# A change to a kernel

A Trainium2 kernel in Tile for eight cores. Each change is traced through the code before it is run; then its result is given, and at the end why.

## The inputs

From the reference program:

~~~python
D_MODEL = 1024
BATCH = 1
SEQ = 1024
DEPTH = 1
EPS = 1e-6
A_HEAD_DIM = 64
A_HEADS_PER_GROUP = 4
A_GROUPS = ((128, 1), (512, 4), (2048, 16))
A_HEADS = A_HEADS_PER_GROUP * len(A_GROUPS)
A_WIDTH = A_HEADS * A_HEAD_DIM
A_OUT = A_HEADS_PER_GROUP * A_HEAD_DIM
A_ROT_DIM = A_HEAD_DIM // 4
A_ROPE_THETA = 500000.0
B_HEADS = 8
B_NOPE = 64
B_ROPE = 32
B_QK = B_NOPE + B_ROPE
B_V = 64
B_Q_RANK = 512
B_KV_RANK = 256
B_ROPE_THETA = 10000.0
B_BLOCK = 128
B_OUT = B_HEADS * B_V
D_FF = 4 * D_MODEL
IN_A = 3 * A_WIDTH
IN_B = B_Q_RANK + B_KV_RANK + B_ROPE
IN_G = 2 * D_MODEL
IN_TOTAL = IN_A + IN_B + IN_G
kernel_name = "hybrid_dilated_swa_mla_block"
_drawn_inputs = setup_float32
def setup_float32(seed: int = 0) -> dict:
    key = jax.random.key(0)
    ks = jax.random.split(key, 18)
    f = jnp.float32
    def w(k, shape):
        return jax.random.normal(k, shape, f) * (shape[0] ** -0.5)
    def gain(k, n):
        return 1.0 + 0.05 * jax.random.normal(k, (n,), f)
    return {
        "x": jax.random.normal(ks[0], (BATCH, SEQ, D_MODEL), f),
        "norm_mix_pre": gain(ks[1], D_MODEL),
        "w_in": w(ks[2], (D_MODEL, IN_TOTAL)),
        "b_gate": 0.02 * jax.random.normal(ks[3], (IN_G,), f),
        "mla_q_norm": gain(ks[4], B_Q_RANK),
        "mla_w_uq": w(ks[5], (B_Q_RANK, B_HEADS * B_QK)),
        "mla_kv_norm": gain(ks[6], B_KV_RANK),
        "mla_w_ukv": w(ks[7], (B_KV_RANK, B_HEADS * (B_NOPE + B_V))),
        "w_o_a": w(ks[8], (A_OUT, D_MODEL)),
        "w_o_b": w(ks[9], (B_OUT, D_MODEL)),
        "w_out": w(ks[10], (D_MODEL, D_MODEL)),
        "norm_mix_post": gain(ks[11], D_MODEL),
        "norm_mlp_pre": gain(ks[12], D_MODEL),
        "w_ff1": w(ks[13], (D_MODEL, D_FF)),
        "w_ff2": w(ks[14], (D_FF, D_MODEL)),
        "norm_mlp_post": gain(ks[15], D_MODEL),
    }
def setup_float32(seed=0):
    import zlib
    import numpy as np
    out = dict(_drawn_inputs(seed))
    spreads = {}
    factors = {'b_gate': 8.0}
    for name, (base, spread) in spreads.items():
        noise = np.random.default_rng([zlib.crc32(name.encode()), seed]).standard_normal(out[name].shape)
        drawn = base * np.exp(spread * noise) if base else spread * noise
        out[name] = __import__('jax').numpy.asarray(drawn.astype(out[name].dtype))
    for name, factor in factors.items():
        out[name] = (out[name] * factor).astype(out[name].dtype)
    return out
def setup_inputs():
    return {k: jnp.asarray(v).astype(jnp.bfloat16) for k, v in setup_float32(0).items()}
~~~

## The kernel

This version passes the check below. Lines that stand in the diff are not repeated here, as marked.

~~~python
import ml_dtypes
import numpy as np
from contextlib import ExitStack
import concourse.bass as bass
import concourse.tile as tile
from concourse import mybir
from concourse.kernels.custom_comms.operand import DstId, remote_transfer
from concourse.libnrt import PhysicalAddress, get_dma_mask_from_physical, logical_to_physical_core_id
from concourse.masks import make_identity
F32 = mybir.dt.float32
BF16 = mybir.dt.bfloat16
ACT = mybir.ActivationFunctionType
ALU = mybir.AluOpType
AX = mybir.AxisListType
P = 128
NC = 8
EPS = 1e-6
ALL = ("core_a", "core_b", "hbm")
NEG = -1.0e30
GROUPS = [list(range(NC))]
WIN = (0, 24, 56, 80)
def input_shard_spec() -> dict[str, tuple]:
    return {
        "mla_w_uq": (None, ALL),
        "mla_w_ukv": (None, ALL),
        "w_ff1": (None, "hbm"),
        "w_ff2": ("hbm", None),
    }
def _tables():
    tok = np.arange(1024, dtype=np.float64)
    fa = 500000.0 ** (-(np.arange(8) * 2.0 / 16))
    fb = 10000.0 ** (-(np.arange(16) * 2.0 / 32))
    aa = (tok[:, None].astype(np.float32) * fa.astype(np.float32)[None]).astype(np.float64)
    ab = (tok[:, None].astype(np.float32) * fb.astype(np.float32)[None]).astype(np.float64)
    cs = np.concatenate(
        [np.cos(aa), np.sin(aa), 0.125 * np.cos(aa), 0.125 * np.sin(aa), np.cos(ab), np.sin(ab)], axis=1
    )
    cs = cs.reshape(128, 8, 64).transpose(1, 0, 2).astype(np.float32)
    order = (np.arange(128)[None, :] * 8 + np.arange(8)[:, None]).reshape(-1)
    sc = 96.0 ** -0.5
    ct = np.cos(ab[order]).T * sc
    st = np.sin(ab[order]).T * sc
    qt = np.concatenate([ct, ct, st, st], axis=0)
    masks = np.zeros((8, 128, 2176), np.float32)
    i = np.arange(128)
    r = np.arange(8)
    for c in range(8):
        t = 8 * i + c
        m0 = np.full((128, 8, 48), NEG)
        for j in range(4):
            ks = 8 * (WIN[j] + np.arange(48))[None, :] + r[:, None]
            tq = t[32 * j : 32 * j + 32]
            m0[32 * j : 32 * j + 32] = np.where(np.abs(tq[:, None, None] - ks[None]) <= 64, 0.0, NEG)
        masks[c, :, 0:384] = m0.reshape(128, 384)
        sub = 2 * i + c // 4
        k1 = 2 * i[:, None] + np.arange(2)[None, :]
        masks[c, :, 384:640] = np.where(np.abs(sub[:, None, None] - k1.T[None]) <= 64, 0.0, NEG).reshape(128, 256)
        same = np.where((i[:, None] % 2) == (i[None, :] % 2), 0.0, NEG)
        masks[c, :, 640:768] = same
        k0 = 8 * i[:, None] + r[None, :]
        masks[c, :, 768:1792] = np.where(np.abs(k0[:, :, None] - t[None, None, :]) <= 64, 0.0, NEG).reshape(128, 1024)
        masks[c, :, 1792:2048] = np.where(np.abs(k1[:, :, None] - sub[None, None, :]) <= 64, 0.0, NEG).reshape(128, 256)
        masks[c, :, 2048:2176] = same
    return cs, qt.astype(ml_dtypes.bfloat16), masks.astype(ml_dtypes.bfloat16)
def kernel(tc: tile.TileContext, ins: dict, outs: list) -> None:
    nc = tc.nc
    cs_np, qt_np, mk_np = _tables()
    cs_d = nc.inline_tensor(cs_np, name="rope_rows")
    qt_d = nc.inline_tensor(qt_np, name="rope_cols")
    mk_d = nc.inline_tensor(mk_np, name="band_masks")
    with ExitStack() as es:
        const = es.enter_context(tc.sbuf_pool(name="const", bufs=1))
        wp = es.enter_context(tc.sbuf_pool(name="wp", bufs=7))
        mm = es.enter_context(tc.psum_pool(name="mm", bufs=4))
        big = es.enter_context(tc.psum_pool(name="big", bufs=2))
        at = const
        def mm_tile(shape, dt=F32):
            return mm.tile(shape, dt, name="mm", tag="mm")
        def big_tile():
            return big.tile([P, 1024], F32, name="big", tag="big")
        def bc(ap, shape):
            return ap.to_broadcast(shape)
# ... lines 83 to 163 stand in the diff
        nc.vector.memset(send_k[64:65, :, :], 1.0)
        send_v = at.tile([P, 8, 65], BF16, name="send_v")
        nc.vector.memset(send_v[:, :, 64:65], 1.0)
        kT = at.tile([97, 1024], BF16, name="kT")
        nc.vector.memset(kT[96:97, :], 1.0)
        k2a = at.tile([65, 4, P], BF16, name="k2a")
        nc.vector.memset(k2a[64:65, :, :], 1.0)
        v2 = at.tile([P, 4, 65], BF16, name="v2")
        nc.vector.memset(v2[:, :, 64:65], 1.0)
        vb = at.tile([P, 8, 65], BF16, name="vb")
        nc.vector.memset(vb[:, :, 64:65], 1.0)
        mhalf = const.tile([P, 1], F32, name="mhalf")
        nc.vector.memset(mhalf[:], -0.5)
        mone = const.tile([P, 1], F32, name="mone")
        nc.vector.memset(mone[:], -1.0)
        junk = const.tile([P, 1024], BF16, name="junk")
        def mean_sq(src, n, name, acc=None, scale=None):
            s = acc if acc is not None else const.tile([P, 1], F32, name=name)[:]
            w = src.shape[-1]
            nc.scalar.activation(junk[:, 0:w], src, ACT.Square, scale=n**-0.5 if scale is None else scale, accum_out=s)
            return s
        def rpow(ms, name, power=-0.5):
            r = const.tile([P, 1], F32, name=name)
            t = const.tile([P, 1], F32, name=name + "_t")
            nc.gpsimd.tensor_scalar(t[:], ms, EPS, None, ALU.add)
            nc.gpsimd.tensor_tensor(r[:], t[:], (mhalf if power == -0.5 else mone)[:], ALU.pow)
            return r
        r = rpow(mean_sq(x_sb[:], 1024.0, "ssq_x"), "rx")
        xs = const.tile([P, 1024], BF16, name="xs")
        nc.vector.tensor_scalar(xs[:], x_sb[:], r[:], None, ALU.mult)
        pT = mm_tile([P, 8, P], BF16)
        for k in range(8):
# ... lines 196 to 206 stand in the diff
            x4 = src.rearrange("p h (two f) -> p h two f", two=2)
            cc = bc(cs[:, c_off : c_off + half].unsqueeze(1).unsqueeze(1), [P, heads, 2, half])
            ss = bc(cs[:, s_off : s_off + half].unsqueeze(1).unsqueeze(1), [P, heads, 2, half])
            n = heads * 2 * half
            t1 = rt1[:, 0:n].rearrange("p (h two f) -> p h two f", two=2, f=half)
            t2 = rt2[:, 0:n].rearrange("p (h two f) -> p h two f", two=2, f=half)
            nc.vector.tensor_tensor(t1, x4, cc, ALU.mult)
            nc.vector.tensor_tensor(t2, x4, ss, ALU.mult)
            nc.vector.tensor_tensor(dst[:, :, 0:half], t1[:, :, 0, :], t2[:, :, 1, :], ALU.subtract)
            nc.vector.tensor_tensor(dst[:, :, half : 2 * half], t1[:, :, 1, :], t2[:, :, 0, :], ALU.add)
        ps = proj(w_kv, 288)
        r = rpow(mean_sq(ps[:, 0:256], 256.0, "ssq_kv"), "rkv")
        kvc = at.tile([P, 288], BF16, name="kvc")
        rope(kvc[:, 256:288].unsqueeze(1), ps[:, 256:288].unsqueeze(1), 1, 16, 32, 48)
        nc.vector.tensor_scalar(kvc[:, 0:256], ps[:, 0:256], r[:], None, ALU.mult)
        pT = mm_tile([P, 8, P], BF16)
        for k in range(2):
            nc.tensor.transpose(pT[:, k, :], kvc[:, 128 * k : 128 * k + 128], ident[:])
        nc.tensor.transpose(pT[64:96, 2, :], kvc[:, 256:288], ident[:])
        nc.vector.tensor_copy(send_l[:, 4:6, :], pT[:, 0:2, :])
        nc.vector.tensor_copy(send_l[64:96, 6, :], pT[64:96, 2, :])
        ps = proj(w_qc, 512)
        r = rpow(mean_sq(ps[:], 512.0, "ssq_q"), "rq")
        qc = at.tile([P, 512], BF16, name="qc")
        nc.vector.tensor_scalar(qc[:], ps[:], r[:], None, ALU.mult)
# ... lines 232 to 319 stand in the diff
        ot = at.tile([64, 8, P], BF16, name="ot")
        nc.vector.tensor_copy(ot[:], pT[:])
        og = at.tile([64, 8, P], BF16, name="og")
# ... lines 323 to 335 stand in the diff
        v1a = at.tile([P, 2, 4, 65], BF16, name="v1a")
        nc.vector.tensor_copy(v1a[:], ev_v[:].rearrange("p (r c) h e -> p r c h e", c=4)[:, :, bass.ds(c4, 1), 4:8, :].squeeze(2))
        mx = at.tile([P, 4], F32, name="mx")
        nm = at.tile([P, 4], BF16, name="nm")
        sj = at.tile([P, 2, 2, 384], BF16, name="sj")
        for h in range(4):
            sp = big_tile()
            for j in range(4):
                nc.tensor.matmul(sp[32 * j : 32 * j + 32, 0:384], lhsT=qa[0:64, h, 32 * j : 32 * j + 32], rhs=ev_k[0:64, :, h, WIN[j] : WIN[j] + 48], start=True, stop=True)
            nc.tensor.matmul(sp[:, 512:768], lhsT=qa[0:64, 4 + h, :], rhs=k1a[0:64, :, h, :], start=True, stop=True)
            nc.tensor.matmul(sp[:, 768:896], lhsT=qa[0:64, 8 + h, :], rhs=k2a[0:64, h, :], start=True, stop=True)
            nc.vector.tensor_tensor_reduce(
                sj[:, h % 2, :, :],
                sp[:].rearrange("p (b f) -> p b f", b=2)[:, :, 0:384],
# ... lines 350 to 365 stand in the diff
                lo, hi = 4 * b, min(4 * b + 4, 11)
                w = (hi - lo) * P
                ps = mm_tile([P, 512])
                for t in range(lo, hi):
# ... lines 370 to 403 stand in the diff
        mixT = at.tile([P, 8, P], BF16, name="mixT")
        for b in range(2):
            ps = mm_tile([P, 4, P])
            for m in range(4):
# ... lines 408 to 415 stand in the diff
        yg = const.tile([P, 1024], F32, name="yg", tag="t8_1")
        h1 = const.tile([P, 1024], BF16, name="h1")
        nc.vector.tensor_scalar(g_mp[:], g_mp[:], 0.5, None, ALU.mult)
        for n in range(2):
            sl = slice(512 * n, 512 * n + 512)
            for k in range(8):
                nc.tensor.matmul(py[:, sl], lhsT=mixT[:, k, :], rhs=w_out[k // 4][:, k % 4, sl], start=(k == 0), stop=(k == 7))
            mean_sq(py[:, sl], 4096.0, "", acc=ssy[:, n : n + 1])
            nc.vector.tensor_tensor(yg[:, sl], py[:, sl], g_mp[:, sl], ALU.mult)
        sy = const.tile([P, 1], F32, name="sy")
        nc.gpsimd.tensor_tensor(sy[:], ssy[:, 0:1], ssy[:, 1:2], ALU.add)
        ry = rpow(sy[:], "ry")
        nc.vector.scalar_tensor_tensor(h1[:], yg[:], ry[:], x_sb[:], ALU.mult, ALU.add)
        rh2 = rpow(mean_sq(h1[:], 1024.0, "ssq_h"), "rh2", power=-1.0)
        rh2s = const.tile([P, 1], F32, name="rh2s")
        nc.gpsimd.tensor_scalar(rh2s[:], rh2[:], 1.0 / 32.0, None, ALU.mult)
        pT = mm_tile([P, 8, P], BF16)
        for k in range(8):
            nc.tensor.transpose(pT[:, k, :], h1[:, k::8], ident[:])
        hT = const.tile([P, 8, P], BF16, name="hT")
        nc.vector.tensor_tensor(hT[:], pT[:], bc(g_fpre[:].unsqueeze(2), [P, 8, P]), ALU.mult)
        def pair_send(cc, sem, dst, src):
            for arm in tc.SwitchCoreId([mybir.EngineType.Pool], n=128):
                to = logical_to_physical_core_id(arm.logical ^ 1, 0, trn_type="TRN2")
                pa = PhysicalAddress.from_phys(to)
                cc.remote_dma_fused(
                    [
                        remote_transfer(
                            dst_ids=[DstId(rid=pa.rid, pnc=pa.pnc)],
                            dma_engine_mask=get_dma_mask_from_physical(arm.pa.phys, to),
                            remote_sem=sem.sem,
                            src=src,
                            dst=dst,
                        )
                    ]
                )
        hP = const.tile([P, 8, P], BF16, name="hP")
        fP = const.tile([P, 1024], BF16, name="fP")
        fS = const.tile([P, 1024], BF16, name="fS")
        ffa = const.tile([P, 2, 16, P], BF16, name="ffa", tag="t8_0")
        ff = [ffa[:, s, :, :] for s in range(2)]
        def ff1(s, j, src):
            ps = mm_tile([P, 4, P])
            for m in range(4):
                for k in range(8):
                    nc.tensor.matmul(ps[:, m, :], lhsT=w_f1[j][:, k, P * m : P * m + P], rhs=src[:, k, :], start=(k == 0), stop=(k == 7))
            rl_ = const.tile([P, 4, P], BF16, name="relu", tag="relu", bufs=2)
# ... lines 463 to 469 stand in the diff
            for j in (0, 1):
                ff1(0, j, hT)
            for j in (0, 1):
                ff1(1, j, hP)
            for j in (2, 3):
                ff1(1, j, hP)
            for j in (2, 3):
                ff1(0, j, hT)
            pp = big_tile()
            for n in range(2):
                sl = slice(512 * n, 512 * n + 512)
                for m in range(16):
                    nc.tensor.matmul(pp[:, sl], lhsT=ff[1][:, m, :], rhs=w_f2[m // 4][:, m % 4, sl], start=(m == 0), stop=(m == 15))
                if n == 0:
                    nc.vector.tensor_copy(fS[:, sl], pp[:, sl])
                else:
                    nc.scalar.activation(fS[:, sl], pp[:, sl], ACT.Copy)
            pair_send(cc, cc.sems[1], fP[:], fS[:])
            cc.wait_inc(cc.sems[1], 16, acquire=[fP[:]], expected_ns=3000)
        pf = big_tile()
        ssf = const.tile([P, 2], F32, name="ssf")
        fg = yg
        for n in range(2):
            sl = slice(512 * n, 512 * n + 512)
            for m in range(16):
                nc.tensor.matmul(pf[:, sl], lhsT=ff[0][:, m, :], rhs=w_f2[m // 4][:, m % 4, sl], start=(m == 0), stop=False)
            nc.tensor.matmul(pf[:, sl], lhsT=ident[:], rhs=fP[:, sl], start=False, stop=True)
            mean_sq(pf[:, sl], 1024.0, "", acc=ssf[:, n : n + 1], scale=rh2s[:])
            nc.vector.tensor_tensor(fg[:, sl], pf[:, sl], g_fp[:, sl], ALU.mult)
        sf = const.tile([P, 1], F32, name="sf")
        nc.gpsimd.tensor_tensor(sf[:], ssf[:, 0:1], ssf[:, 1:2], ALU.add)
        rf = rpow(sf[:], "rf")
        ra = const.tile([P, 1], F32, name="ra")
        nc.gpsimd.tensor_tensor(ra[:], rf[:], rh2[:], ALU.mult)
        mine = const.tile([P, 1024], BF16, name="mine")
# ... lines 505 to 510 stand in the diff
~~~

## The check

Each version is built for the chip and then run in the instruction-level simulator with its race detector on. The run must end, and the outputs must be finite and agree with the reference within bounds. A version can fail by a data race, a semaphore race, a deadlock, NaN or inf, wrong values, a read of memory that it has not written, or a refusal by the build. The simulator fills memory that was never written with NaN and refuses most reads of bytes that still belong to an earlier tile. Tile gives a tile its slot at its first write; tiles of one tag take their slots in the order in which the code first writes them, while other ready work may be reordered; a deadlock over slots is found when the kernel is built.

## Change 1, to the kernel above

~~~diff
--- before.py
+++ after.py
@@ -83,81 +83,54 @@
         warm = const.tile([P, 1], F32, name="warm")
         nc.vector.memset(warm[:], 0.0)
         nc.scalar.activation(warm[:], warm[:], ACT.Exp)
+        es.enter_context(tc.manual_schedule(engines={mybir.EngineType.PE, mybir.EngineType.SP}))
         pid = nc.sync.partition_id()
         x_sb = const.tile([P, 1024], BF16, name="x_sb")
         nc.sync.dma_start(out=x_sb[:], in_=ins["x"][0].rearrange("(i c) d -> i c d", c=NC)[:, bass.ds(pid, 1), :].squeeze(1))
+        g_pre = const.tile([P, 8], BF16, name="g_pre")
+        nc.scalar.dma_start(out=g_pre[:], in_=ins["norm_mix_pre"][:].rearrange("(p k) -> p k", k=8))
+        SYNC = mybir.DependencyInfo(mybir.DependencyClass.Sync, mybir.DependencyReason.DATA)
         queue = []
-        def wload(out, in_, eng=None):
-            d = (eng or nc.sync).dma_start(out=out, in_=in_)
+        def wload(out, in_, after=None):
+            d = nc.sync.dma_start(out=out, in_=in_)
             if len(queue) >= 3:
-                tc.add_manual_dep(
-                    d.ins,
-                    queue[-3].ins.name,
-                    mybir.DependencyInfo(mybir.DependencyClass.Sync, mybir.DependencyReason.DATA),
-                    reason="keep few weight loads in flight",
-                )
+                tc.add_manual_dep(d.ins, queue[-3].ins.name, SYNC, reason="keep few weight loads in flight")
+            if after is not None:
+                tc.add_manual_dep(d.ins, after.ins.name, SYNC, reason="let the exchange go first")
             queue.append(d)
         win = ins["w_in"][:].rearrange("(p k) n -> p k n", k=8)
-        def load_w(cols, eng=None, split=1):
+        def load_w(cols, src=win, after=None):
             t = wp.tile([P, 8, 512], BF16, name="w", tag="w")
             o = 0
-            kk = 8 // split
             for a, b in cols:
-                for s in range(split):
-                    wload(t[:, kk * s : kk * s + kk, o : o + b - a], win[:, kk * s : kk * s + kk, a:b], eng)
+                kk = 4 if b - a == 512 else 8
+                for k in range(0, 8, kk):
+                    wload(t[:, k : k + kk, o : o + b - a], src[:, k : k + kk, a:b], after)
                 o += b - a
             return t
         def load_rows(src, lo, nk):
             t = wp.tile([P, 4, 1024], BF16, name="w", tag="w")
-            wload(t[:, 0:nk, :], src.rearrange("(k p) n -> p k n", p=P)[:, lo : lo + nk, :])
+            for k in range(0, nk, 2):
+                wload(t[:, k : k + 2, :], src.rearrange("(k p) n -> p k n", p=P)[:, lo + k : lo + k + 2, :])
             return t
         w_kv = load_w([(2816, 3104)])
-        w_qc = load_w([(2304, 2816)], eng=nc.scalar, split=2)
-        g_pre = const.tile([P, 8], BF16, name="g_pre")
-        nc.sync.dma_start(out=g_pre[:], in_=ins["norm_mix_pre"][:].rearrange("(p k) -> p k", k=8))
+        w_qc = load_w([(2304, 2816)])
         cs = const.tile([P, 64], F32, name="cs")
         nc.sync.dma_start(out=cs[:], in_=cs_d[bass.ds(pid, 1), :, :].squeeze(0))
         w_k = load_w([(768, 1280)])
-        w_v = load_w([(1536, 2048)])
         uq = const.tile([P, 4, 128], BF16, name="uq")
-        nc.sync.dma_start(out=uq[:, :, 0:96], in_=ins["mla_w_uq"][:].rearrange("(k p) n -> p k n", p=P))
         ukv = const.tile([P, 2, 128], BF16, name="ukv")
-        nc.sync.dma_start(out=ukv[:], in_=ins["mla_w_ukv"][:].rearrange("(k p) n -> p k n", p=P))
         gq = const.tile([P, 4], BF16, name="gq")
         gkv = const.tile([P, 2], BF16, name="gkv")
+        qtab = const.tile([P, 1024], BF16, name="qtab")
         with nc.allow_non_contiguous_dma(reason="small gains"):
+            nc.sync.dma_start(out=uq[:, :, 0:96], in_=ins["mla_w_uq"][:].rearrange("(k p) n -> p k n", p=P))
+            nc.sync.dma_start(out=ukv[:], in_=ins["mla_w_ukv"][:].rearrange("(k p) n -> p k n", p=P))
             nc.sync.dma_start(out=gq[:], in_=ins["mla_q_norm"][:].rearrange("(k p) -> p k", p=P))
             nc.sync.dma_start(out=gkv[:], in_=ins["mla_kv_norm"][:].rearrange("(k p) -> p k", p=P))
-        qtab = const.tile([P, 1024], BF16, name="qtab")
         nc.sync.dma_start(out=qtab[64:128, :], in_=qt_d[:, :])
-        w_q0 = load_w([(0, 512)])
-        w_2 = load_w([(512, 768), (1280, 1536)])
-        w_v2 = load_w([(2048, 2304)])
-        masks = const.tile([P, 2176], BF16, name="masks")
-        nc.sync.dma_start(out=masks[:], in_=mk_d[bass.ds(pid, 1), :, :].squeeze(0))
-        brow = const.tile([1, 2048], BF16, name="brow")
-        nc.sync.dma_start(out=brow[:], in_=ins["b_gate"][:].unsqueeze(0))
-        w_g = [load_w([(3104 + 512 * j, 3616 + 512 * j)]) for j in range(4)]
-        g_mp = const.tile([P, 1024], BF16, name="g_mp")
-        nc.sync.dma_start(out=g_mp[:], in_=ins["norm_mix_post"][:].partition_broadcast(P))
-        g_fp = const.tile([P, 1024], BF16, name="g_fp")
-        nc.sync.dma_start(out=g_fp[:], in_=ins["norm_mlp_post"][:].partition_broadcast(P))
-        g_fpre = const.tile([P, 8], BF16, name="g_fpre")
-        nc.sync.dma_start(out=g_fpre[:], in_=ins["norm_mlp_pre"][:].rearrange("(p k) -> p k", k=8))
-        w_oa = load_rows(ins["w_o_a"][:], 0, 2)
-        w_ob = load_rows(ins["w_o_b"][:], 0, 4)
-        w_out = [load_rows(ins["w_out"][:], 4 * j, 4) for j in range(2)]
-        wf1 = ins["w_ff1"][:].rearrange("(p k) n -> p k n", k=8)
-        w_f1 = []
-        for j in range(4):
-            t = wp.tile([P, 8, 512], BF16, name="w", tag="w")
-            wload(t[:], wf1[:, :, 512 * j : 512 * j + 512])
-            w_f1.append(t)
-        w_f2 = [load_rows(ins["w_ff2"][:], 4 * j, 4) for j in range(4)]
         ident = const.tile([P, P], BF16, name="ident")
         make_identity(nc, ident[:])
-        ones1 = const.tile([1, P], BF16, name="ones1")
-        nc.vector.memset(ones1[:], 1.0)
         send_l = at.tile([P, 7, P], BF16, name="send_l")
         nc.vector.memset(send_l[:, 6, :], 0.0)
         send_k = at.tile([65, 8, P], BF16, name="send_k")
@@ -196,11 +169,32 @@
             nc.tensor.transpose(pT[:, k, :], xs[:, k::8], ident[:])
         xT = const.tile([P, 8, P], BF16, name="xT")
         nc.vector.tensor_tensor(xT[:], pT[:], bc(g_pre[:].unsqueeze(2), [P, 8, P]), ALU.mult)
-        def proj(w, n):
+        fillers = []
+        def fill(n):
+            while n > 0 and fillers:
+                try:
+                    next(fillers[0])
+                    n -= 1
+                except StopIteration:
+                    fillers.pop(0)
+        def finish(g):
+            while g in fillers:
+                fill(1)
+        def queue_fill(g):
+            fillers.append(g)
+            return g
+        def proj_steps(w, n, done):
             ps = mm_tile([P, 512])
             for k in range(8):
                 nc.tensor.matmul(ps[:, 0:n], lhsT=xT[:, k, :], rhs=w[:, k, 0:n], start=(k == 0), stop=(k == 7))
-            return ps
+                if k == 7:
+                    done(ps)
+                yield
+        def proj(w, n):
+            got = []
+            for _ in proj_steps(w, n, got.append):
+                pass
+            return got[0]
         rt1 = at.tile([P, 128], F32, name="rt1")
         rt2 = at.tile([P, 128], F32, name="rt2")
         def rope(dst, src, heads, half, c_off, s_off):
@@ -232,88 +226,164 @@
         pT = mm_tile([P, 8, P], BF16)
         for k in range(4):
             nc.tensor.transpose(pT[:, k, :], qc[:, 128 * k : 128 * k + 128], ident[:])
-        nc.vector.tensor_copy(send_l[:, 0:4, :], pT[:, 0:4, :])
+        ready = nc.vector.tensor_copy(send_l[:, 0:4, :], pT[:, 0:4, :])
+        w_v = load_w([(1536, 2048)], after=ready)
+        w_q0 = load_w([(0, 512)])
+        w_2 = load_w([(512, 768), (1280, 1536)])
+        masks = const.tile([P, 2176], BF16, name="masks")
+        nc.sync.dma_start(out=masks[:], in_=mk_d[bass.ds(pid, 1), :, :].squeeze(0))
+        w_v2 = load_w([(2048, 2304)])
+        brow = const.tile([16, P], BF16, name="brow")
+        nc.sync.dma_start(out=brow[:], in_=ins["b_gate"][:].rearrange("(n p) -> n p", p=P))
+        w_g = [load_w([(3104 + 512 * j, 3616 + 512 * j)]) for j in range(4)]
+        w_oa = load_rows(ins["w_o_a"][:], 0, 2)
+        w_ob = load_rows(ins["w_o_b"][:], 0, 4)
+        g_mp = const.tile([P, 1024], BF16, name="g_mp")
+        nc.sync.dma_start(out=g_mp[:], in_=ins["norm_mix_post"][:].partition_broadcast(P))
+        g_fp = const.tile([P, 1024], BF16, name="g_fp")
+        nc.sync.dma_start(out=g_fp[:], in_=ins["norm_mlp_post"][:].partition_broadcast(P))
+        g_fpre = const.tile([P, 8], BF16, name="g_fpre")
+        nc.sync.dma_start(out=g_fpre[:], in_=ins["norm_mlp_pre"][:].rearrange("(p k) -> p k", k=8))
+        w_out = [load_rows(ins["w_out"][:], 4 * j, 4) for j in range(2)]
+        wf1 = ins["w_ff1"][:].rearrange("(p k) n -> p k n", k=8)
+        w_f1 = [load_w([(512 * j, 512 * j + 512)], src=wf1) for j in range(4)]
+        w_f2 = [load_rows(ins["w_ff2"][:], 4 * j, 4) for j in range(4)]
         def qk_rows(ps, lo, n, scale, name, coff):
             h = n // 64
             t = at.tile([P, n], BF16, name=name)
             nc.scalar.activation(t[:], ps[:, lo : lo + n], ACT.Copy, scale=scale)
             rope(t[:].rearrange("p (h e) -> p h e", e=64)[:, :, 0:16], ps[:, lo : lo + n].rearrange("p (h e) -> p h e", e=64)[:, :, 0:16], h, 8, coff, coff + 8)
             return t
-        def heads_T(dst, srcs):
+        def heads_T(dst, s):
             pT = mm_tile([P, 8, P], BF16)
-            n = 0
-            for s in srcs:
-                for k in range(s.shape[-1] // P):
-                    nc.tensor.transpose(pT[:, n, :], s[:, P * k : P * k + P], ident[:])
-                    n += 1
+            n = s.shape[-1] // P
+            for k in range(n):
+                nc.tensor.transpose(pT[:, k, :], s[:, P * k : P * k + P], ident[:])
             nc.vector.tensor_copy(dst[0:64, 0 : 2 * n : 2, :], pT[0:64, 0:n, :])
             nc.vector.tensor_copy(dst[0:64, 1 : 2 * n : 2, :], pT[64:128, 0:n, :])
+        def gather(dst, src, sem):
+            inc = cc.remote_dma_broadcast_einops(dst[:].rearrange("p r s t -> p r (s t)"), src[:].rearrange("p s t -> p (s t)"), remote_sem=sem, repeat="R p f -> S p R f")
+            cc.wait_inc(sem, inc, acquire=[dst[:]])
+        qa = at.tile([65, 12, P], BF16, name="qa")
+        rows = {}
+        def fill_v(ps):
+            nc.scalar.activation(send_v[:, :, 0:64], ps[:].rearrange("p (h e) -> p h e", e=64), ACT.Copy)
+            gather(ev_v, send_v, cc.sems[2])
+        def fill_q0(ps):
+            rows["q0"] = qk_rows(ps, 0, 512, 0.125, "q01", 16)
+        def fill_2(ps):
+            rows["q2"] = qk_rows(ps, 0, 256, 0.125, "q2", 16)
+            rows["k2"] = qk_rows(ps, 256, 256, 1.0, "k2", 0)
+        def fill_v2(ps):
+            nc.scalar.activation(v2[:, :, 0:64], ps[:, 0:256].rearrange("p (h e) -> p h e", e=64), ACT.Copy)
+        gates = at.tile([P, 16, P], BF16, name="gates")
+        bg = const.tile([P, 16], F32, name="bg")
+        def gate_steps(j):
+            if j == 0:
+                pb = mm_tile([P, 16], BF16)
+                nc.tensor.transpose(pb[:], brow[:], ident[0:16, 0:16])
+                nc.vector.tensor_scalar(bg[:], pb[:], 0.5, None, ALU.mult)
+            ps = mm_tile([P, 4, P])
+            for m in range(4):
+                for k in range(8):
+                    nc.tensor.matmul(ps[:, m, :], lhsT=w_g[j][:, k, P * m : P * m + P], rhs=xT[:, k, :], start=(k == 0), stop=(k == 7))
+                    if k == 3:
+                        yield
+                n = 4 * j + m
+                nc.scalar.activation(gates[:, n, :], ps[:, m, :], ACT.Tanh, scale=0.5, bias=bg[:, n : n + 1])
+                yield
         ev_l = at.tile([P, 8, 7, P], BF16, name="ev_l")
         ev_k = at.tile([65, 8, 8, P], BF16, name="ev_k", tag="t16")
         ev_v = at.tile([P, 8, 8, 65], BF16, name="ev_v")
         with tc.collective(replica_groups=GROUPS, shared_outs=[ev_l[:], ev_k[:], ev_v[:]], sems=3) as cc:
-            inc = cc.remote_dma_broadcast_einops(ev_l[:].rearrange("p r s t -> p r (s t)"), send_l[:].rearrange("p s t -> p (s t)"), remote_sem=cc.sems[0], repeat="R p f -> S p R f")
-            cc.wait_inc(cc.sems[0], inc, acquire=[ev_l[:]])
-            heads_T(send_k, [qk_rows(proj(w_k, 512), 0, 512, 1.0, "k01", 0)])
-            inc = cc.remote_dma_broadcast_einops(ev_k[:].rearrange("p r s t -> p r (s t)"), send_k[:].rearrange("p s t -> p (s t)"), remote_sem=cc.sems[1], repeat="R p f -> S p R f")
-            cc.wait_inc(cc.sems[1], inc, acquire=[ev_k[:]])
-            ps = proj(w_v, 512)
-            nc.scalar.activation(send_v[:, :, 0:64], ps[:].rearrange("p (h e) -> p h e", e=64), ACT.Copy)
-            inc = cc.remote_dma_broadcast_einops(ev_v[:].rearrange("p r s t -> p r (s t)"), send_v[:].rearrange("p s t -> p (s t)"), remote_sem=cc.sems[2], repeat="R p f -> S p R f")
-            cc.wait_inc(cc.sems[2], inc, acquire=[ev_v[:]])
-        nc.vector.tensor_tensor(uq[:, :, 0:96], uq[:, :, 0:96], bc(gq[:].unsqueeze(2), [P, 4, 96]), ALU.mult)
-        nc.vector.tensor_scalar(uq[:, :, 96:112], uq[:, :, 80:96], -1.0, None, ALU.mult)
-        nc.vector.tensor_copy(uq[:, :, 112:128], uq[:, :, 64:80])
-        nc.vector.tensor_tensor(ukv[:], ukv[:], bc(gkv[:].unsqueeze(2), [P, 2, P]), ALU.mult)
-        qT = at.tile([97, 1024], BF16, name="qT")
-        nc.vector.tensor_copy(kT[64:96, :].rearrange("p (r t) -> p r t", t=P), ev_l[64:96, :, 6, :])
-        rp = at.tile([P, 2, 512], BF16, name="rp")
-        for hf in range(2):
-            sl = slice(512 * hf, 512 * hf + 512)
-            ps = mm_tile([P, 512])
-            for k in range(2):
-                nc.tensor.matmul(ps[0:64, :], lhsT=ukv[:, k, 0:64], rhs=ev_l[:, 4 * hf : 4 * hf + 4, 4 + k, :], start=(k == 0), stop=(k == 1))
-            nc.scalar.activation(kT[0:64, sl], ps[0:64, :], ACT.Copy)
-        for hf in range(2):
-            sl = slice(512 * hf, 512 * hf + 512)
-            ps = mm_tile([P, 512])
-            for k in range(4):
-                nc.tensor.matmul(ps[:], lhsT=uq[:, k, :], rhs=ev_l[:, 4 * hf : 4 * hf + 4, k, :], start=(k == 0), stop=(k == 3))
-            nc.scalar.activation(qT[0:64, sl], ps[0:64, :], ACT.Copy, scale=96.0 ** -0.5)
-            nc.vector.tensor_tensor(rp[64:96, 0, :], ps[64:96, :], qtab[64:96, sl], ALU.mult)
-            nc.vector.tensor_tensor(rp[64:96, 1, :], ps[96:128, :], qtab[96:128, sl], ALU.mult)
-            nc.vector.tensor_tensor(qT[64:96, sl], rp[64:96, 0, :], rp[64:96, 1, :], ALU.add)
+            gather(ev_l, send_l, cc.sems[0])
+            heads_T(send_k, qk_rows(proj(w_k, 512), 0, 512, 1.0, "k01", 0))
+            gather(ev_k, send_k, cc.sems[1])
+            nc.vector.tensor_tensor(uq[:, :, 0:96], uq[:, :, 0:96], bc(gq[:].unsqueeze(2), [P, 4, 96]), ALU.mult)
+            nc.vector.tensor_scalar(uq[:, :, 96:112], uq[:, :, 80:96], -1.0, None, ALU.mult)
+            nc.vector.tensor_copy(uq[:, :, 112:128], uq[:, :, 64:80])
+            nc.vector.tensor_tensor(ukv[:], ukv[:], bc(gkv[:].unsqueeze(2), [P, 2, P]), ALU.mult)
+            qT = at.tile([97, 1024], BF16, name="qT")
+            nc.vector.tensor_copy(kT[64:96, :].rearrange("p (r t) -> p r t", t=P), ev_l[64:96, :, 6, :])
+            rp = at.tile([P, 2, 512], BF16, name="rp")
+            for hf in range(2):
+                sl = slice(512 * hf, 512 * hf + 512)
+                ps = mm_tile([P, 512])
+                for k in range(2):
+                    nc.tensor.matmul(ps[0:64, :], lhsT=ukv[:, k, 0:64], rhs=ev_l[:, 4 * hf : 4 * hf + 4, 4 + k, :], start=(k == 0), stop=(k == 1))
+                nc.scalar.activation(kT[0:64, sl], ps[0:64, :], ACT.Copy)
+            for hf in range(2):
+                sl = slice(512 * hf, 512 * hf + 512)
+                ps = mm_tile([P, 512])
+                for k in range(4):
+                    nc.tensor.matmul(ps[:], lhsT=uq[:, k, :], rhs=ev_l[:, 4 * hf : 4 * hf + 4, k, :], start=(k == 0), stop=(k == 3))
+                nc.scalar.activation(qT[0:64, sl], ps[0:64, :], ACT.Copy, scale=96.0 ** -0.5)
+                nc.vector.tensor_tensor(rp[64:96, 0, :], ps[64:96, :], qtab[64:96, sl], ALU.mult)
+                nc.vector.tensor_tensor(rp[64:96, 1, :], ps[96:128, :], qtab[96:128, sl], ALU.mult)
+                nc.vector.tensor_tensor(qT[64:96, sl], rp[64:96, 0, :], rp[64:96, 1, :], ALU.add)
+            queue_fill(proj_steps(w_v, 512, fill_v))
+            fill(99)
+        queue_fill(proj_steps(w_q0, 512, fill_q0))
+        queue_fill(proj_steps(w_2, 512, fill_2))
+        queue_fill(proj_steps(w_v2, 256, fill_v2))
+        for j in range(4):
+            queue_fill(gate_steps(j))
         zm = at.tile([P, 8], BF16, name="zm")
         pt = [at.tile([P, 8, 512], BF16, name="pt%d" % hf, tag="t8_%d" % hf) for hf in range(2)]
         om = at.tile([P, 8, 64], BF16, name="om")
         rl = at.tile([P, 8], F32, name="rl")
-        for hf in range(2):
-            for t in range(4 * hf, 4 * hf + 4):
-                sp = big_tile()
-                for n in range(2):
-                    nc.tensor.matmul(sp[:, 512 * n : 512 * n + 512], lhsT=qT[0:96, P * t : P * t + P], rhs=kT[0:96, 512 * n : 512 * n + 512], start=True, stop=True)
-                nc.vector.tensor_reduce(zm[:, t : t + 1], sp[:], axis=AX.X, op=ALU.max, negate=True)
+        def mla_s(t):
+            sp = big_tile()
+            for n in range(2):
+                nc.tensor.matmul(sp[:, 512 * n : 512 * n + 512], lhsT=qT[0:96, P * t : P * t + P], rhs=kT[0:96, 512 * n : 512 * n + 512], start=True, stop=True)
+            nc.vector.tensor_reduce(zm[:, t : t + 1], sp[:], axis=AX.X, op=ALU.max, negate=True)
+        def mla_max(hf):
             ps = mm_tile([P, 4, P])
             for t in range(4):
                 nc.tensor.matmul(ps[96:97, t, :], lhsT=zm[:, 4 * hf + t : 4 * hf + t + 1], rhs=ident[:], start=True, stop=True)
             nc.vector.tensor_copy(qT[96:97, 512 * hf : 512 * hf + 512], ps[96:97, :, :].rearrange("p a b -> p (a b)"))
-            if hf == 0:
-                ps = mm_tile([P, 8, 64])
-                for t in range(8):
-                    for k in range(2):
-                        nc.tensor.matmul(ps[:, t, :], lhsT=ev_l[:, t, 4 + k, :], rhs=ukv[:, k, 64:128], start=(k == 0), stop=(k == 1))
-                nc.scalar.activation(vb[:, :, 0:64], ps[:], ACT.Copy)
-        for hf in range(2):
+        def mla_st(hf, kt):
+            ps = mm_tile([P, 512])
+            nc.tensor.matmul(ps[:], lhsT=kT[:, P * kt : P * kt + P], rhs=qT[:, 512 * hf : 512 * hf + 512], start=True, stop=True)
+            nc.scalar.activation(pt[hf][:, kt, :], ps[:], ACT.Exp)
+        def mla_pv(hf, t, po):
             for kt in range(8):
-                ps = mm_tile([P, 512])
-                nc.tensor.matmul(ps[:], lhsT=kT[:, P * kt : P * kt + P], rhs=qT[:, 512 * hf : 512 * hf + 512], start=True, stop=True)
-                nc.scalar.activation(pt[hf][:, kt, :], ps[:], ACT.Exp)
-            po = mm_tile([P, 4, P])
-            for t in range(4):
-                for kt in range(8):
-                    nc.tensor.matmul(po[:, t, 0:65], lhsT=pt[hf][:, kt, P * t : P * t + P], rhs=vb[:, kt, :], start=(kt == 0), stop=(kt == 7))
+                nc.tensor.matmul(po[:, t, 0:65], lhsT=pt[hf][:, kt, P * t : P * t + P], rhs=vb[:, kt, :], start=(kt == 0), stop=(kt == 7))
+        def mla_norm(hf, po):
             nc.vector.reciprocal(rl[:, 4 * hf : 4 * hf + 4], po[:, :, 64:65].squeeze(2))
             nc.vector.tensor_tensor(om[:, 4 * hf : 4 * hf + 4, :], po[:, :, 0:64], bc(rl[:, 4 * hf : 4 * hf + 4].unsqueeze(2), [P, 4, 64]), ALU.mult)
+        for t in range(4):
+            mla_s(t)
+            fill(1)
+        ps = mm_tile([P, 8, 64])
+        for t in range(8):
+            for k in range(2):
+                nc.tensor.matmul(ps[:, t, :], lhsT=ev_l[:, t, 4 + k, :], rhs=ukv[:, k, 64:128], start=(k == 0), stop=(k == 1))
+        nc.scalar.activation(vb[:, :, 0:64], ps[:], ACT.Copy)
+        mla_max(0)
+        fill(2)
+        for i in range(4):
+            mla_s(4 + i)
+            mla_st(0, 2 * i)
+            mla_st(0, 2 * i + 1)
+        fill(2)
+        mla_max(1)
+        po = mm_tile([P, 4, P])
+        for i in range(4):
+            fill(1)
+            mla_st(1, 2 * i)
+            mla_pv(0, i, po)
+            mla_st(1, 2 * i + 1)
+        mla_norm(0, po)
+        fill(4)
+        po = mm_tile([P, 4, P])
+        for i in range(4):
+            mla_pv(1, i, po)
+        mla_norm(1, po)
+        while "k2" not in rows:
+            fill(1)
+        heads_T(qa[:, 0:8, :], rows["q0"])
+        fill(4)
         pT = mm_tile([64, 8, P], BF16)
         for t in range(8):
             nc.tensor.transpose(pT[:, t, :], om[:, t, :], ident[:])
@@ -323,13 +393,8 @@
         with tc.collective(replica_groups=GROUPS, shared_outs=[og[:]], sems=1) as cc:
             inc = cc.remote_dma_broadcast_einops(og[:], ot[:], remote_sem=cc.sems[0], rearrange="R p S f -> S p R f")
             cc.wait_inc(cc.sems[0], inc, acquire=[og[:]])
-        qa = at.tile([65, 12, P], BF16, name="qa")
-        heads_T(qa[:, 0:8, :], [qk_rows(proj(w_q0, 512), 0, 512, 0.125, "q01", 16)])
-        ps2 = proj(w_2, 512)
-        heads_T(qa[:, 8:12, :], [qk_rows(ps2, 0, 256, 0.125, "q2", 16)])
-        heads_T(k2a, [qk_rows(ps2, 256, 256, 1.0, "k2", 0)])
-        ps = proj(w_v2, 256)
-        nc.scalar.activation(v2[:, :, 0:64], ps[:, 0:256].rearrange("p (h e) -> p h e", e=64), ACT.Copy)
+        heads_T(qa[:, 8:12, :], rows["q2"])
+        heads_T(k2a, rows["k2"])
         c4 = nc.vector.partition_id() % 4
         k1a = at.tile([65, 2, 4, P], BF16, name="k1a")
         nc.vector.tensor_copy(k1a[:], ev_k[:].rearrange("p (r c) s t -> p r c s t", c=4)[:, :, bass.ds(c4, 1), 4:8, :].squeeze(2))
@@ -350,16 +415,19 @@
                 masks[:, 0:768].rearrange("p (b f) -> p b f", b=2),
                 1.0, -3.0e38, ALU.add, ALU.max, mx[:, h : h + 1],
             )
+            fill(1)
+        fill(3)
         nc.vector.tensor_scalar(nm[:], mx[:], -1.0, None, ALU.mult)
         ps = mm_tile([P, 4, P])
         for h in range(4):
             nc.tensor.matmul(ps[64:65, h, :], lhsT=nm[:, h : h + 1], rhs=ident[:], start=True, stop=True)
         for g in range(3):
             nc.vector.tensor_copy(qa[64:65, 4 * g : 4 * g + 4, :], ps[64:65, :, :])
-        po = mm_tile([P, 4, P])
-        for h in range(4):
+        fill(4)
+        pod = mm_tile([P, 4, P])
+        pds = []
+        def dil_st(h):
             kk = [ev_k[:, t, h, :] for t in range(8)] + [k1a[:, t, h, :] for t in range(2)] + [k2a[:, h, :]]
-            vv = [ev_v[:, t, h, :] for t in range(8)] + [v1a[:, t, h, :] for t in range(2)] + [v2[:, h, :]]
             qq = [qa[:, h, :]] * 8 + [qa[:, 4 + h, :]] * 2 + [qa[:, 8 + h, :]]
             pd = at.tile([P, 11, P], BF16, name="pd", tag="pd", bufs=2)
             for b in range(3):
@@ -370,34 +438,25 @@
                     nc.tensor.matmul(ps[:, P * (t - lo) : P * (t - lo) + P], lhsT=kk[t], rhs=qq[t], start=(t == lo), stop=False)
                 nc.tensor.matmul(ps[:, 0:w], lhsT=ident[:], rhs=masks[:, 768 + 512 * b : 768 + 512 * b + w], start=False, stop=True)
                 nc.scalar.activation(pd[:, lo:hi, :].rearrange("p a b -> p (a b)"), ps[:, 0:w], ACT.Exp)
+            return pd
+        def dil_pv(h, pd):
+            vv = [ev_v[:, t, h, :] for t in range(8)] + [v1a[:, t, h, :] for t in range(2)] + [v2[:, h, :]]
             for t in range(11):
-                nc.tensor.matmul(po[:, h, 0:65], lhsT=pd[:, t, :], rhs=vv[t], start=(t == 0), stop=(t == 10))
+                nc.tensor.matmul(pod[:, h, 0:65], lhsT=pd[:, t, :], rhs=vv[t], start=(t == 0), stop=(t == 10))
+        prev = dil_st(0)
+        for h in range(1, 4):
+            fill(1)
+            cur = dil_st(h)
+            dil_pv(h - 1, prev)
+            prev = cur
+        fill(3)
+        dil_pv(3, prev)
         rd = at.tile([P, 4], F32, name="rd")
-        nc.vector.reciprocal(rd[:], po[:, :, 64:65].squeeze(2))
+        nc.vector.reciprocal(rd[:], pod[:, :, 64:65].squeeze(2))
         oa = at.tile([P, 4, 64], BF16, name="oa")
-        nc.vector.tensor_tensor(oa[:], po[:, :, 0:64], bc(rd[:].unsqueeze(2), [P, 4, 64]), ALU.mult)
-        pT = mm_tile([P, 8, P], BF16)
-        for k in range(2):
-            nc.tensor.transpose(pT[:, k, :], oa[:, 2 * k : 2 * k + 2, :].rearrange("p a b -> p (a b)"), ident[:])
-        oaT = at.tile([P, 2, P], BF16, name="oaT")
-        nc.vector.tensor_copy(oaT[:], pT[:, 0:2, :])
-        gates = at.tile([P, 16, P], BF16, name="gates")
-        for j in range(4):
-            ps = mm_tile([P, 4, P])
-            for m in range(4):
-                for k in range(8):
-                    nc.tensor.matmul(ps[:, m, :], lhsT=w_g[j][:, k, P * m : P * m + P], rhs=xT[:, k, :], start=(k == 0), stop=False)
-                c = 512 * j + P * m
-                nc.tensor.matmul(ps[:, m, :], lhsT=brow[:, c : c + P], rhs=ones1[:], start=False, stop=True)
-            nc.scalar.activation(gates[:, 4 * j : 4 * j + 4, :], ps[:], ACT.Tanh, scale=0.5)
+        nc.vector.tensor_tensor(oa[:], pod[:, :, 0:64], bc(rd[:].unsqueeze(2), [P, 4, 64]), ALU.mult)
+        fill(99)
         m1 = at.tile([P, 8, P], BF16, name="m1")
-        for b in range(2):
-            ps = mm_tile([P, 4, P])
-            for m in range(4):
-                for k in range(2):
-                    n = P * (4 * b + m)
-                    nc.tensor.matmul(ps[:, m, :], lhsT=w_oa[:, k, n : n + P], rhs=oaT[:, k, :], start=(k == 0), stop=(k == 1))
-            nc.vector.scalar_tensor_tensor(m1[:, 4 * b : 4 * b + 4, :], gates[:, 4 * b : 4 * b + 4, :], 1.0, ps[:], ALU.add, ALU.mult)
         obT = at.tile([P, 4, P], BF16, name="obT")
         nc.vector.tensor_copy(obT[0:64, :, :], og[:, 0::2, :])
         nc.scalar.activation(obT[64:128, :, :], og[:, 1::2, :], ACT.Copy)
@@ -408,8 +467,20 @@
                 for k in range(4):
                     n = P * (4 * b + m)
                     nc.tensor.matmul(ps[:, m, :], lhsT=w_ob[:, k, n : n + P], rhs=obT[:, k, :], start=(k == 0), stop=(k == 3))
+            nc.vector.scalar_tensor_tensor(mixT[:, 4 * b : 4 * b + 4, :], gates[:, 8 + 4 * b : 12 + 4 * b, :], 1.0, ps[:], ALU.add, ALU.mult)
+        pT = mm_tile([P, 8, P], BF16)
+        for k in range(2):
+            nc.tensor.transpose(pT[:, k, :], oa[:, 2 * k : 2 * k + 2, :].rearrange("p a b -> p (a b)"), ident[:])
+        oaT = at.tile([P, 2, P], BF16, name="oaT")
+        nc.vector.tensor_copy(oaT[:], pT[:, 0:2, :])
+        for b in range(2):
+            ps = mm_tile([P, 4, P])
+            for m in range(4):
+                for k in range(2):
+                    n = P * (4 * b + m)
+                    nc.tensor.matmul(ps[:, m, :], lhsT=w_oa[:, k, n : n + P], rhs=oaT[:, k, :], start=(k == 0), stop=(k == 1))
+            nc.vector.scalar_tensor_tensor(m1[:, 4 * b : 4 * b + 4, :], gates[:, 4 * b : 4 * b + 4, :], 1.0, ps[:], ALU.add, ALU.mult)
             half = mixT[:, 4 * b : 4 * b + 4, :]
-            nc.vector.scalar_tensor_tensor(half, gates[:, 8 + 4 * b : 12 + 4 * b, :], 1.0, ps[:], ALU.add, ALU.mult)
             nc.vector.tensor_tensor(half, half, m1[:, 4 * b : 4 * b + 4, :], ALU.add)
         py = big_tile()
         ssy = const.tile([P, 2], F32, name="ssy")
@@ -463,7 +534,7 @@
             nc.scalar.activation(rl_[:], ps[:], ACT.Relu)
             nc.vector.tensor_tensor(ff[s][:, 4 * j : 4 * j + 4, :], rl_[:], rl_[:], ALU.mult)
         every = at.tile([P, 8, 1024], BF16, name="every", tag="t16")
-        cc = es.enter_context(tc.collective(replica_groups=GROUPS, shared_outs=[hP[:], fP[:], every[:]], sems=3))
+        cc = es.enter_context(tc.collective(replica_groups=GROUPS, shared_outs=[hP[:], fP[:], every[:]], sems=4))
         if True:
             pair_send(cc, cc.sems[0], hP[:].rearrange("p k t -> p (k t)"), hT[:].rearrange("p k t -> p (k t)"))
             cc.wait_inc(cc.sems[0], 16, acquire=[hP[:]], expected_ns=3000)
@@ -505,6 +576,27 @@
         for n in range(2):
             sl = slice(512 * n, 512 * n + 512)
             nc.vector.scalar_tensor_tensor(mine[:, sl], fg[:, sl], ra[:], h1[:, sl], ALU.mult, ALU.add)
-        inc = cc.remote_dma_broadcast_einops(every[:], mine[:], remote_sem=cc.sems[2], repeat="R p f -> S p R f")
-        cc.wait_inc(cc.sems[2], inc, acquire=[every[:]])
-        nc.sync.dma_start(out=outs[0][0].rearrange("(i r) d -> i r d", r=8), in_=every[:])
+            for arm in tc.SwitchCoreId([mybir.EngineType.Pool], n=256):
+                rank = arm.logical % NC
+                first = arm.logical - rank
+                phys = [logical_to_physical_core_id(first + q, arm.node_id_4, trn_type="TRN2") for q in range(NC)]
+                masks_to_0 = [get_dma_mask_from_physical(q, phys[0]) for q in phys]
+                if rank:
+                    pa = PhysicalAddress.from_phys(phys[0])
+                    cc.remote_dma_fused(
+                        [
+                            remote_transfer(
+                                dst_ids=[DstId(rid=pa.rid, pnc=pa.pnc)],
+                                dma_engine_mask=masks_to_0[rank],
+                                remote_sem=cc.sems[2 + n].sem,
+                                src=mine[:, sl],
+                                dst=every[:, rank, sl],
+                            )
+                        ]
+                    )
+                else:
+                    inc = sum(bin(q).count("1") for q in masks_to_0[1:])
+                    cc.wait_inc(cc.sems[2 + n], inc, acquire=[every[:]], expected_ns=3000)
+            orow = outs[0][0].rearrange("(i r) d -> i r d", r=8)
+            nc.sync.dma_start(out=orow[:, 1:8, sl], in_=every[:, 1:8, sl])
+            nc.sync.dma_start(out=orow[:, 0:1, sl], in_=mine[:, sl].unsqueeze(1))
~~~

### Trace

1. Hunks in order.
   - Lines 83-163: `manual_schedule` fixes program order on PE and SP. `g_pre` moves to the scalar queue. `load_w` and `load_rows` split their DMAs (tag "w", 7 slots). `w_v` and everything loaded from `w_q0` on move down. `ones1` is dropped.
   - Line 196: a `fillers` list of generators and `proj_steps` (tag "mm", 4 banks).
   - Lines 232-319: the later loads, with `w_v` after `ready`; `gather`; `gate_steps` with `bg`; MLA work moved inside the collective or cut into functions.
   - Lines 323-403: `qa` is filled from `rows`; the dilated attention is software-pipelined (`pd`, 2 slots).
   - Lines 408 on: the b branch writes `mixT` first, then the a branch is added.
   - Line 463: `sems=4`.
   - Line 505: the result goes only to rank 0, in two halves, on `cc.sems[2 + n]`.

2. Can SP, now in order, stall on weight slots? First writes in order are kv 0, qc 1, k 2, v 3, q0 4, w_2 5, v2 6. Then g0..g3 reuse 0..3 (kv, qc, k, v), w_oa takes q0's slot, w_ob w_2's, w_out0 v2's, w_out1 g0's, f1_0..f1_2 take g1..g3, f1_3 takes w_ob's, f2_0 w_oa's, f2_1 and f2_2 the two `w_out` slots, and f2_3 takes f1_0's. Each predecessor's last PE use needs only loads earlier on SP. f1_0 is last read by `ff1(1, 0, hP)`, which needs no f2 tile. The cycle does not exist.

3. `w_v = load_w([(1536, 2048)], after=ready)` makes SP wait for the copy into `send_l`. That copy needs `x_sb`, `g_pre`, `w_kv`, `w_qc`, `cs` and `ident`. All SP items among them precede `w_v`, and `g_pre` is on the scalar queue. `uq`, `ukv`, `gq`, `gkv` and `qtab` also precede it. Closed.

4. Loads by shape. Width 512 gives kk=4, k=0 and 4; widths 288 and 256 give kk=8. `load_rows` with nk=2 makes one trip, with nk=4 two (k=0, 2). Every byte later read is written. `w_f1` passes `src=wf1`, 2048 local columns, j=3 ending at 2048.

5. Does each filler result exist before its reader? The queue is q0 8 steps, w_2 8, v2 8, gates 4 x 8 = 32. Fills: four after `mla_s` give 4, then 6, then 8. The eighth step calls `fill_q0`, so `rows["q0"]` exists. The loop with `mla_pv(0, i, po)` gives 12, and `fill(4)` gives 16, so `fill_2` sets q2 and k2. The `while "k2" not in rows` loop makes no trip. After `heads_T`, 20. The four score heads make 24, which runs `fill_v2`, before `dil_pv` reads `v2`. `fill(99)` finishes the gates before `mixT`. Every reader follows its writer in program order.

6. `w_v` uses `gather(ev_v, send_v, cc.sems[2])` inside a callback. Which `cc` does it see? `fill(99)` runs it within the first `with ... as cc`, before the name is rebound, and that collective has `sems=3`. The later callbacks do not call `gather`.

7. PSUM banks: mm 4 x 1 plus big 2 x 2 is 8. Longest holds are `po` (or `pod`), one half-finished filler `ps`, and the current score `ps`: three. In gate 0 `pb` is added, but its only reader is the DVE scaling into `bg`, which frees it without PE. No slot cycle follows.

8. Accumulation groups across yields: gate m pauses at k=3, and interleaved matmuls go to other tiles, hence other banks. Within one gate bank the groups m=0..3 run one after another, so a later `start=True` clears only bits of finished sums; the Trainium skill's PSUM page says bits are cleared, not data. `po[:, t, 0:65]` groups are likewise sequential. The ACT read of `ps[:, m, :]` beside the next matmul in the same bank is ordered by Tile's bank tracking.

9. Gate bias: `brow` is now [16, 128] with row n holding b_gate[128n:128n+128]. The BF16 transpose gives [128, 16], an even unit-step count. `bg` is 0.5*b in F32, and `tanh(0.5*z + bg)` equals the old tanh(0.5*(z+b)). n = 4j+m runs 0..15, matching `gates[:, n, :]`. The [P,1] pointer bias is legal on ScalarE.

10. MLA order: `mla_max(0)` follows `mla_s(0..3)`, before `mla_st(0, 0)`. `mla_s(4..7)` and `mla_st(0, 0..7)` end before `mla_max(1)`. `mla_pv(0, 0)` then needs all eight kt of `pt[0]`, which are done. `mla_pv(1, i)` follows `mla_st(1, 7)`. `vb` is written before any PV.

11. `pd` with 2 slots: `dil_st(0)`, `dil_st(1)`, `dil_pv(0)`, `dil_st(2)` reuses head 0's slot after its reader, `dil_pv(1)`, `dil_st(3)`, `dil_pv(2)`, `dil_pv(3)`. No PE cycle.

12. `mixT`: the first loop writes (gates 8..15 + 1)*b, the second computes `m1` from gates 0..7 and adds it. Both halves are initialised before the add.

13. Final transfer. Ranks 1..7 send `mine[:, sl]` to `every[:, rank, sl]` on rank 0 with semaphore 2 or 3; four exist. Rank 0 waits for the popcounts of seven masks. Is this consistent with `pair_send`, which waits 16? That agrees if a pair mask has 16 engines, each incrementing once; the mask function is not printed. The halves use separate semaphores, so n=1 arrivals cannot satisfy the n=0 wait. n=0's store reads columns 0..511 while n=1 arrives in 512..1023: disjoint.

14. What do ranks 1..7 store? `nc.sync.dma_start(out=orow[:, 1:8, sl], in_=every[:, 1:8, sl])` is outside the arms and runs on every core. There nobody wrote `every`; the slot holds `ev_k` on partitions 0-64. Those cores' outputs are therefore junk or NaN. On rank 0, rows 1..7 are acquired and row 0 comes from `mine`, so its output is complete. Statically, `every` has a write in the send arms and an `acquire` in the other arm, so Tile sees a writer before the read. Whether the check inspects the other cores' copies, or refuses their read, is not settled by the printed lines; the explicit `first` and `masks_to_0` show a gather to one core meant as the output.

15. SBUF: `brow` falls from 4096 to 256 bytes per partition, `ones1` goes, `bg` adds 64. No growth.

16. Weighing. Slots, banks, semaphores and values close in steps 2 to 13. The one open place is step 14: if ranks 1..7 count, the failure is a read of unwritten or foreign bytes (G). Only rank 0's copy is made whole, and its riskiest access is closed by `cc.wait_inc(cc.sems[2 + n], inc, acquire=[every[:]], expected_ns=3000)`. The forecast is a pass, with G as the main alternative.

Verdict before the run: it passes the check (chance of passing: 62 in 100).

### Result

The version read memory that it had not written, or went out of bounds.

~~~text
concourse.bass_interp.WorkerFailure: Worker process crashed during simulation: 5 (exit code 1), 6 (exit code 1)
Worker 5 raised RuntimeError: Attempt to read data for sbuf tensor every_1101 (id: 118) accessed memory that's potentially conflicting with
- ev_k_304 (line 296, id: 73)
(The other workers' errors are in this exception's `raised`, and on stderr.)
~~~

## Why change 1 failed

Another version passed the same check. Against the failing version:

~~~diff
--- before.py
+++ after.py
@@ -598,5 +598,6 @@
                     inc = sum(bin(q).count("1") for q in masks_to_0[1:])
                     cc.wait_inc(cc.sems[2 + n], inc, acquire=[every[:]], expected_ns=3000)
             orow = outs[0][0].rearrange("(i r) d -> i r d", r=8)
-            nc.sync.dma_start(out=orow[:, 1:8, sl], in_=every[:, 1:8, sl])
-            nc.sync.dma_start(out=orow[:, 0:1, sl], in_=mine[:, sl].unsqueeze(1))
+            with tc.If(pid == 0):
+                nc.sync.dma_start(out=orow[:, 1:8, sl], in_=every[:, 1:8, sl])
+                nc.sync.dma_start(out=orow[:, 0:1, sl], in_=mine[:, sl].unsqueeze(1))
~~~

The message says worker 5 read `every_1101` where bytes may still belong to `ev_k_304`. Both tiles carry `tag="t16"` in `const`, whose `bufs=1`, so `every` takes the slot that `ev_k` filled.

The change replaces an all-to-all broadcast by a send to one core. In `SwitchCoreId`, an arm with nonzero `rank` only pushes `mine[:, sl]` into `every[:, rank, sl]` of `phys[0]`; its own `every` receives nothing. Only the `else` arm, rank 0, announces arrivals with `cc.wait_inc(..., acquire=[every[:]], ...)`. Yet `nc.sync.dma_start(out=orow[:, 1:8, sl], in_=every[:, 1:8, sl])` stands after the join and runs on all eight cores. On core 4 (worker 5) it reads a slot last holding `ev_k`. The deciding rule, that most reads of bytes still belonging to an earlier tile are refused, comes from the check's description and the message. Worker 6 also crashed; its error is not printed, likely the same read.

The repair puts both stores under `tc.If(pid == 0)`, so only the core that receives the rows reads them. That cures the read.

On a chip nothing would refuse the read: cores 1 to 7 would store leftover bytes into their own `outs[0]`. That harms the result only if those copies are used; the printed code does not settle it.

The trace in hindsight. Step 14 reached the exact lines and the exact bytes: it said the store "runs on every core", that nobody wrote `every` there, and that the slot held `ev_k`. It then set this aside because "Tile sees a writer before the read" and because rank 0's copy was plainly the intended output. Tile's static view of a writer does not put bytes in that core's slot, and the simulator judges the read itself, not whether its result is used. The check's text, "refuses most reads of bytes that still belong to an earlier tile", together with `tag="t16"` on both tiles and the store outside the arms, gave the answer. Step 14 left that refusal as "not settled", and step 16 let intent outweigh it.

Step 14 also named "a write in the send arms". The send's `dst` writes the peer's `every`, never the sender's own, so no arm of ranks 1 to 7 fills the local tile.

To carry over. When a broadcast becomes a send to one core, check that every read of the receive buffer is also confined to that core; on the others, where nothing has written the buffer and its slot held an earlier tile, most reads are refused, even if the result would be ignored.
